# A change to a kernel

A Trainium2 kernel in raw Bass. Each change is traced through the code before it is run; then its result is given, and at the end why.

## The inputs

From the reference program:

~~~python
D_MODEL = 2048
BATCH = 1
SEQ = 256
DEPTH = 1
CTX_LEN = 256
GRID_W = 64
HEAD_DIM = 128
ATT_W = (3 * D_MODEL) // 4
N_Q_HEADS = ATT_W // HEAD_DIM
N_KV_HEADS = 4
Q_PER_KV = N_Q_HEADS // N_KV_HEADS
KV_W = N_KV_HEADS * HEAD_DIM
FNET_W = D_MODEL // 4
N_FNET_GROUPS = 4
FNET_GROUP = FNET_W // N_FNET_GROUPS
ROPE_THETA = 10000.0
ROPE_AXIS_DIM = HEAD_DIM // 2
ROPE_NFREQ = ROPE_AXIS_DIM // 2
Q_BLOCK = 128
EPS = 1e-6
OFF_Q = 0
OFF_K = OFF_Q + ATT_W
OFF_V = OFF_K + KV_W
OFF_ZA = OFF_V + KV_W
OFF_UB = OFF_ZA + ATT_W
OFF_ZB = OFF_UB + FNET_W
OFF_GA = OFF_ZB + FNET_W
OFF_GB = OFF_GA + D_MODEL
IN_W = OFF_GB + D_MODEL
R_ZA = 0
R_UB = OFF_UB - OFF_ZA
R_ZB = OFF_ZB - OFF_ZA
R_GA = OFF_GA - OFF_ZA
R_GB = OFF_GB - OFF_ZA
SB_HEADS = 16
SB_HEAD_DIM = 128
SB_BLOCK = 128
GDN_HEADS = 16
GDN_K_DIM = 128
GDN_V_DIM = 128
GDN_CONV = 4
GDN_CHUNK = 64
D_FF = -(-8 * D_MODEL // (3 * 256)) * 256
D_SB = SB_HEADS * SB_HEAD_DIM
D_GDN_K = GDN_HEADS * GDN_K_DIM
def setup_inputs(seed=0):
    out = dict(first_inputs(seed))
    for name, value in second_inputs(seed + 1).items():
        if name != "x":
            out[name + "_2"] = value
    return out
def setup_inputs(seed=0):
    import zlib
    import numpy as np
    out = dict(_drawn_inputs(seed))
    spreads = {}
    factors = {'ctx': 3.473,
     'b_ada': 8.0,
     'norm_g': 8.0,
     'q_norm_g': 8.0,
     'k_norm_g': 8.0,
     'final_g': 5.395,
     'b_mod_2': 2.756,
     'norm1_w_2': 8.0,
     'q_norm_w_2': 26.307,
     'k_norm_w_2': 28.749,
     'o_norm_w_2': 8.0,
     'norm2_w_2': 8.0}
    for name, (base, spread) in spreads.items():
        noise = np.random.default_rng([zlib.crc32(name.encode()), seed]).standard_normal(out[name].shape)
        drawn = base * np.exp(spread * noise) if base else spread * noise
        out[name] = __import__('jax').numpy.asarray(drawn.astype(out[name].dtype))
    for name, factor in factors.items():
        out[name] = (out[name] * factor).astype(out[name].dtype)
    return out
~~~

## The kernel

This version passes the check below. Parts that the changes do not touch are left out, as marked.

~~~python
from collections import deque
from contextlib import ExitStack
import numpy as np
import concourse.bass as bass
from concourse import mybir
ACT = mybir.ActivationFunctionType
ALU = mybir.AluOpType
AX = mybir.AxisListType
F32 = mybir.dt.float32
F32R = mybir.dt.float32r
BF16 = mybir.dt.bfloat16
I32 = mybir.dt.int32
EPS = 1e-6
QS = 128 ** -0.5
NR, NH, NL = 7, 5, 4
HEADS = 5
S_PLACE = (1, 7), (1, 7), (2, 7), (2, 15), (3, 7), (3, 11), (3, 15), (4, 11), (4, 15), (4, 15)
V_LATE, Z_LATE = 1, 1
R_Q, R_GATE, R_OUT, R_MIX, R_PROJ, R_FF = 1.08, 1.08, 1.05, 0.3, 1.0, 1.0
CALLS = 4
MARGIN = 0.2
AHEAD = 3
LOADS = 8
C_C, C_CC, C_C2, C_BADA, C_NG, C_FG, C_BMOD, C_N1, C_N2 = 0, 16, 32, 48, 96, 112, 128, 224, 240
C_QG, C_KG, C_QN, C_KN, C_ON, C_SEL, C_EPS, C_CONV = 256, 257, 258, 259, 260, 261, 263, 264
N_COLS = C_CONV + 192
M_SX, M_AX, M_SC, M_AC, M_GATE, M_MOD, M_A1, M_A2 = 0, 1, 2, 3, 4, 5, 11, 12
K_ID, K_ONE, K_CT, K_ST, K_DFT, K_CS = 0, 128, 256, 512, 768, 1792
N_K1 = 2048
K_TRI, K_TRII, K_MASK, K_M1, K_MNEG, K_SBM = 256, 384, 512, 896, 1024, 1280
N_K2 = 1408
class Count:
    def __init__(self, handle):
        self.handle, self.value = handle, 0
    def add(self, n, when):
        self.value += n
        return [(self, self.value, when)]
def expected(tokens):
    return max((t[2] for t in tokens), default=0.0)
class Queue:
    def __init__(self, done):
        self.ops, self.done, self.seen, self.time = [], done, {}, 0.0
    def wait(self, tokens):
        self.time = max(self.time, expected(tokens))
        for count, value, _ in tokens:
            if self.seen.get(count, 0) < value:
                self.seen[count] = value
                self.ops.append((count, value))
    def put(self, fn, needs, tell=True, cost=0.1):
        self.wait(needs)
        self.time += cost
        if not tell:
            self.ops.append(fn)
            return None
        count = self.done
        self.ops.append(lambda e: fn(e).then_inc(count.handle, 1))
        return count.add(1, self.time + 0.12)
    def mark(self):
        return [(self.done, self.done.value, self.time)]
    def play(self, e):
        for op in self.ops:
            if isinstance(op, tuple):
                e.wait_ge(op[0].handle, op[1])
            else:
                op(e)
class Store:
    def __init__(self, items, reserve=0):
        self.free = deque((x, []) for x in items)
        self.reserve = reserve
        self.leaving, self.left = [], []
    def take(self):
        while len(self.free) <= self.reserve:
            yield None
        return self.free.popleft()
    def give(self, item, tokens):
        to = self.left if any(item is x for x in self.leaving) else self.free
        to.append((item, tokens))
    def retire(self, items):
        self.leaving = items
        old, self.free = self.free, deque()
        for x in old:
            self.give(*x)
def block_kernel(nc, src, out):
    es = ExitStack()
    sem = lambda name: Count(es.enter_context(nc.semaphore(name)))
# ... lines 86 to 88 left out
    RAW = [place(f"raw{i}", [128, 1024], F32, at + 4096 * i) for i in range(NR)]
    at += 4096 * NR
    HI = [place(f"whi{i}", [128, 1024], F32R, at + 4096 * i) for i in range(NH)]
    at += 4096 * NH
    LO = [place(f"wlo{i}", [128, 1024], F32R, at + 4096 * i) for i in range(NL)]
    at += 4096 * NL
    a_h = at
    H = place("act_hi", [128, 2, 16, 256], F32R, at)
    at += 32768
    L = place("act_lo", [128, 2, 16, 256], F32R, at)
    at += 32768
    a_c = at
    XC = place("xc", [128, 16, 512], F32, a_c)
    KT = place("k_t", [128, 4, 512], F32, a_c)
    V = place("v_tok", [128, 4, 512], F32, a_c + 8192)
    PB = [place(f"prob{i}", [128, 2, 512], F32, a_c + 16384 + 4096 * i) for i in range(2)]
    PTB = [place(f"prob_t{i}", [128, 4, 256], F32, a_c + 24576 + 4096 * i) for i in range(2)]
    MH = place("m_hi", [128, 16, 256], F32R, a_c)
    ML = place("m_lo", [128, 16, 256], F32R, a_c + 16384)
    XS = place("xs", [128, 16, 256], F32, a_h + 16384)
    TX2 = [place(f"tx2_{i}", [128, 512], F32, a_c + 2048 * i) for i in range(4)]
    TX = [place(f"tx{i}", [128, 256], F32, a_c + 8192 + 1024 * i) for i in range(8)]
    MA = place("merge_a", [128, 16, 256], F32, a_c)
    OB = place("out_b", [128, 16, 256], F32, a_c + 16384)
    HR = place("h_res", [128, 16, 256], F32, a_c + 16384)
    FH = place("ff_hi", [128, 6, 256], F32R, a_c)
    FL = place("ff_lo", [128, 6, 256], F32R, a_c + 6144)
    at += 32768
    ACC = place("acc", [128, 2048], F32, at)
# ... lines 118 to 121 left out
    KB = place("kb", [128, 256], BF16, a_k + 1024 + 4 * (N_K2 - 256))
    at += 8192
    COLS = place("cols", [128, N_COLS], F32, at)
    at += 4 * N_COLS
    MOD = place("mod", [128, 16, 16], F32, at)
    at += 1024
    ONER = place("one_r", [128, 128], F32R, at + 384)
    CS = place("c_split", [128, 16, 4], F32R, at)
    CA = place("c_act", [128, 2, 16], F32, at + 256)
    TRIR = place("tri_r", [128, 128], F32R, at + 384 + 512)
    at += 384 + 1024
    BETA = place("beta", [128, 2, 16], F32, at)
    G = place("g", [128, 2, 16], F32, at + 128)
    GB = place("g_bias", [128, 3, 16], F32, at + 256)
    EA = place("ea", [128, 16], F32, at + 448)
    DTB = place("dtb", [128, 16], F32, at + 512)
    at += 576
    SM = [place(f"small{i}", [128, 8], F32, at + 32 * i) for i in range(32)]
# ... lines 140 to 143 left out
    def rounded(tile):
        return next(r for t, r in zip(T2 + TX2, T2R) if t is tile)
# ... lines 146 to 148 left out
    PS = [es.enter_context(nc.psum_tensor(f"ps{i}", [128, 512], F32)) for i in range(8)]
    spill = src["spill"]
    scratch = src["scratch"]
    PE, AC, DV, GP, SP = (Queue(sem(n)) for n in ("pe", "act", "dve", "pool", "sp"))
    raw_in = [sem(f"raw_in{i}") for i in range(NR)]
    banks = Store(PS)
# ... lines 155 to 160 left out
    ones = K1[:, K_ONE:K_ONE + 128]
    one = K1[:, K_ONE:K_ONE + 1]
    col = lambda i, n=1: COLS[:, i:i + n]
    eps = col(C_EPS)
    def k2(i, n=128):
        return K2[:, i - 256:i - 256 + n]
    def size(x):
        n = 1
        for d in x.shape[1:]:
            n *= d
        return n
    table = ["tanh"]
    def ln_table():
        if table[0] != "ln":
            table[0] = "ln"
            AC.put(lambda e: e.preload_act_table_set("natural_log_exp_and_others"), [], tell=False, cost=1.28)
    def act(o, i, func, needs, scale=1.0, bias=None, accum=None):
        kw = {"scale": scale}
        load = 0.0
        if func == ACT.Ln:
            ln_table()
        elif func == ACT.Tanh and table[0] != "tanh":
            table[0], load = "tanh", 1.28
        if bias is not None:
            kw["bias"] = bias
        if accum is not None:
            kw["accum_out"] = accum
        return AC.put(lambda e: e.activation(o, i, func, **kw), needs, cost=load + 0.08 + size(o) / 1200 + 0.09 * (not isinstance(scale, float)))
    def copy(o, i, needs, scale=1.0):
        return act(o, i, ACT.Copy, needs, scale=scale)
    def copy_v(o, i, needs):
        return DV.put(lambda e: e.tensor_copy(o, i), needs, cost=0.09 + size(o) * 0.00104)
    def tt(o, a, b, op, needs, q=None):
        return (q or DV).put(lambda e: e.tensor_tensor(o, a, b, op), needs, cost=(0.15 if q else 0.09) + size(o) * (0.0021 if q else 0.00104))
    def ts(o, a, s1, op0, needs, s2=None, op1=None, q=None):
        cost = (0.16 if q else 0.08) + size(o) * (0.0009 if q else 0.0008)
        if op1 is None:
            return (q or DV).put(lambda e: e.tensor_scalar(o, a, s1, None, op0), needs, cost=cost)
        return (q or DV).put(lambda e: e.tensor_scalar(o, a, s1, s2, op0, op1), needs, cost=cost)
    def stt(o, a, s, b, op0, op1, needs, accum=None):
        kw = {} if accum is None else {"accum_out": accum}
        return DV.put(lambda e: e.scalar_tensor_tensor(o, a, s, b, op0, op1, **kw), needs, cost=0.09 + size(o) * 0.00104)
    def mm(o, w, x, start, stop, needs=(), tell=False):
        cost = 2 * max(0.107, size(o) / 1200) if x.dtype == F32 else max(0.107, size(o) / 2400) + 0.003
        return PE.put(lambda e: e.matmul(o, w, x, start=start, stop=stop), needs, tell, cost)
    def flip(o, i, needs=(), tell=False):
        return PE.put(lambda e: e.transpose(o, i, ident), needs, tell, 0.109)
    def flip_blocks(o, i, needs):
        return DV.put(lambda e: e.transpose(o, i), needs, cost=0.09 + size(o) * 0.00104)
    def dma(o, i, count, needs=(), q=None):
        q = q or SP
        q.wait(needs)
        q.ops.append(lambda e: e.dma_start(o, i).then_inc(count.handle, 16))
        q.time += max(0.65, size(o) * 4 * 128 / 360e3)
        return count.add(16, q.time + 2.0)
    def lo_part(o, full, hi, needs):
        return tt(o, full, hi.bitcast(F32), ALU.subtract, needs)
    def split(kt, s, full, needs, scale=1.0):
        h, l = s[0](kt), s[1](kt)
        t = copy(h, full, needs, scale)
        if scale == 1.0:
            u = lo_part(l, full, h, needs + t)
        else:
            u = stt(l, full, scale, h.bitcast(F32), ALU.mult, ALU.subtract, needs + t)
        return t + u
    pair = lambda j: (lambda kt: H[:, j, kt, :], lambda kt: L[:, j, kt, :])
    U, W = pair(0), pair(1)
    def rsqrt_cols(y, v, t, needs):
        k = ts(y.bitcast(I32), v.bitcast(I32), -0.5, ALU.mult, needs, float(0x5F3759DF), ALU.add, q=GP)
        for _ in range(3):
            k = tt(t, y, y, ALU.mult, k, q=GP)
            k = tt(t, t, v, ALU.mult, k, q=GP)
            k = ts(t, t, -0.5, ALU.mult, k, 1.5, ALU.add, q=GP)
            k = tt(y, y, t, ALU.mult, k, q=GP)
        return k
    def rsqrt_apart(y, v, w, needs):
        k = act(y, v, ACT.Ln, needs)
        k = act(y, y, ACT.Exp, k, scale=-0.5)
        j = act(w, y, ACT.Square, k)
        yield j
        j = stt(w, v, -0.5, w, ALU.mult, ALU.mult, j)
        return stt(y, w, 1.5, y, ALU.add, ALU.mult, j + k)
    jobs = []
    def step():
        moved = False
        for j in list(jobs):
            if j[1] <= PE.time:
                try:
                    toks = next(j[0])
                    j[1] = expected(toks) + MARGIN if toks else PE.time
                    moved = moved or bool(toks)
                except StopIteration:
                    jobs.remove(j)
                    moved = True
        return moved
    def rest():
        if not step():
            later = [j[1] for j in jobs if j[1] > PE.time]
            if later:
                PE.time = min(later)
    def start(gen, n=0):
        for _ in range(n):
            next(gen)
        jobs.append([gen, 0.0])
    def result(gen):
        try:
            next(gen)
        except StopIteration as e:
            return e.value
    def settle():
        n = 0
        while jobs:
            rest()
            n += 1
            assert n < 9000, "jobs do not end"
    def grab_bank():
        n = 0
        while not banks.free:
            rest()
            n += 1
            assert n < 900, "no bank"
        return banks.free.popleft()
    banks.reserve = 1
# ... lines 284 to 286 left out
        def __init__(self, width, rhs, after, gate=None):
            self.width, self.rhs, self.after, self.gate = width, rhs, after, gate
            self.bank = None
    def add(item):
        stream.append(item)
    def gemm(name, weights, pieces, rhs, after, width=256, kt0=0, gate=None):
        u = Unit(width, rhs, after, gate)
        k = 0
        n = sum(pieces)
        for p in pieces:
            add({"kind": "G", "src": weights(k, p), "cols": 128 * p, "unit": u,
                 "kts": list(range(k, k + p)), "last": n - 1, "kt0": kt0})
            k += p
        return u
# ... lines 301 to 355 left out
    state = {}
    def piece(it):
        kind = it["kind"]
        if kind == "G":
            run_gemm(it)
        elif kind == "X":
            it["run"]()
        elif kind in "SBF":
            it["pe"](it)
        if kind in "GSBF":
            step()
    def ready(rhs, kt):
        n = 0
        while True:
            x = rhs(kt)
            if x[2] is not None:
                return x
            rest()
            n += 1
            assert n < 2000, "operand is never queued"
# ... lines 376 to 414 left out
    def together(units, weights, groups=((0, 4), (4, 4), (8, 4), (12, 4))):
        units = [Unit(*u) for u in units]
        out = []
        for k, n in groups:
            m = 2 if n == 4 else 3
            out.append([{"kind": "B", "src": weights(i, m, slice(128 * k, 128 * k + 128 * n)), "shape": m, "cols": 128 * m * n,
                         "pe": run_group, "units": units[i:i + m], "kts": range(k, k + n)} for i in range(0, len(units), m)])
        return out
    def run_group(it):
# ... lines 424 to 427 left out
        for u in it["units"]:
# ... lines 429 to 434 left out
            for kt in it["kts"]:
                xh, xl, needs = ready(u.rhs, kt)
                w = slice(at, at + 128)
                mm(o, hi[:, w], xl, kt == 0, False, needs + it["hi"])
                mm(o, hi[:, w], xh, False, False)
# ... lines 440 to 460 left out
    def first_loads():
        state["cols"] = dma(COLS[:, :], src["cols"], l_cols)
    def act_c():
        cols = state["cols"]
        big, _ = t1.free.popleft()
        toks = []
        for i, c in enumerate((C_C, C_CC, C_C2)):
            t = act(big[:, 16 * i:16 * i + 16], col(c, 16), ACT.Tanh, cols, scale=0.5)
            t = stt(big[:, 64 + 16 * i:80 + 16 * i], big[:, 16 * i:16 * i + 16], 1.0, col(c, 16), ALU.add, ALU.mult, t)
            f = big[:, 128 + 16 * i:144 + 16 * i]
            t = ts(f, big[:, 64 + 16 * i:80 + 16 * i], 0.5, ALU.mult, t)
            if i < 2:
                h = CS[:, :, 2 * i]
                a = copy(h, f, t)
                toks += a + lo_part(CS[:, :, 2 * i + 1], f, h, a + t)
            if i != 1:
                j = 0 if i == 0 else 1
                toks += copy(CA[:, j, :], f, t)
        state["c_act"] = toks
        t1.give(big, toks)
    GROUPS = ((0, 2), (2, 2), (4, 4), (8, 4), (12, 4))
    def s_pe(it):
        sec, j, kts = it["sec"], it["j"], it["kts"]
        c = 128 * GROUPS[j][1]
        if kts[0] == 0:
            state["rows", sec], free = grab_bank()
            PE.wait(free)
            PE.wait(state["c_act"])
        b = state["rows", sec]
        n = it["n"]
        PE.wait(it["hi"])
        last = None
        for x, w in ((0, HI[n % NH]), (1, LO[n % NL])):
            if x:
                PE.wait(it["lo"])
            for k, kt in enumerate(kts):
                last = mm(b[0:4, 0:c], CS[:, kt, :], w[:, c * k:c * k + c], kt == 0 and x == 0, kt == 15 and x == 1,
                          tell=(kt == kts[-1] and x == 1))
        pe_free[("hi", n)] = pe_free[("lo", n)] = last
        if kts[-1] == 15:
            start(s_cols(j, sec, b, last))
    def s_cols(j, sec, bank, tok):
# ... lines 503 to 507 left out
        for b in range(n):
            last = mm(bank[:, 2 * b:2 * b + 2], rows[0:4, 128 * b:128 * b + 128], COLS[0:4, C_SEL:C_SEL + 2], True, True, t,
                      tell=b == n - 1)
        t2.give(rows, last)
        toks = []
        for s in range(2):
            bias = col(C_BADA + 16 * (1 - sec) + k, n)
            i = bank[:, 0:2 * n].rearrange("p (b s) -> p s b", s=2)[:, s, :]
            slot = (M_AX, M_SX)[sec] + 2 * s
            o = MOD[:, slot, k:k + n]
            t = tt(o, i, bias, ALU.add, last)
            toks += t
            if sec == 0:
                toks += stt(o, o, 1.0, col(C_NG + k, n), ALU.add, ALU.mult, t)
        banks.give(bank, toks)
        state["mod", sec, j] = toks
        if sec == 1:
            start(h_group(j))
    def squares():
        bank, f = yield from banks.take()
        for kt in range(16):
            sq, g = yield from t2.take()
            x = XC[:, kt, :]
            if kt % 2:
                t = tt(sq[:, :], x, x, ALU.mult, state["xc"][kt // 4] + g)
            else:
                t = act(sq[:, :], x, ACT.Square, state["xc"][kt // 4] + g)
            t = mm(bank[:, :], ones, sq[:, :], kt == 0, kt == 15, t + f + state["k1"], tell=True)
            t2.give(sq, t)
        state["squares"] = bank, t
    def norm_in():
        bank, t = state["squares"]
# ... lines 540 to 550 left out
    def tiles_of(j):
        return range(GROUPS[j][0], sum(GROUPS[j]))
    def scale_x(j):
        y, r = state["r_in"]
        for kt in tiles_of(j):
            state["xr", kt] = tt(XC[:, kt, :], XC[:, kt, :], y[:, :], ALU.mult, r, q=GP)
        if j == len(GROUPS) - 1:
            t2.give(y, state["xr", 15])
# ... lines 559 to 580 left out
    def rhs_u(kt):
        return H[:, 0, kt, :], L[:, 0, kt, :], operand.get(("u", kt))
    def rhs_w(kt):
        return H[:, 1, kt, :], L[:, 1, kt, :], operand.get(("w", kt))
    def rhs_both(kt):
        return H[:, :, kt, :], L[:, :, kt, :], operand.get(("u", kt))
    kv_tok = {}
    def swap_halves(o, i, count, needs):
        dma(o[0:64, :], i[64:128, :], count, needs)
        return dma(o[64:128, :], i[0:64, :], count)
    def k_job(kv, bank, tok):
        sq, f = yield from t2.take()
# ... lines 593 to 600 left out
        bank, f = yield from banks.take()
# ... lines 602 to 630 left out
        bank, f = yield from banks.take()
# ... lines 632 to 639 left out
    def silu_job(key, bank, tok):
        w, f = yield from t1.take()
        a = act(w[:, 0:256], bank[:, 0:256], ACT.Tanh, tok + f, scale=0.5)
        a = stt(w[:, 0:256], w[:, 0:256], 1.0, bank[:, 0:256], ALU.add, ALU.mult, a)
        banks.give(bank, a)
        gate_tile[key] = w, a
    def q_job(h, bank, tok):
        kv = h // 3
        sq, f = yield from t1.take()
# ... lines 649 to 656 left out
        bank, f = yield from banks.take()
# ... lines 658 to 715 left out
        bank, f = yield from banks.take()
# ... lines 717 to 731 left out
        bank, f = yield from banks.take()
# ... lines 733 to 742 left out
        bank, f = yield from banks.take()
# ... lines 744 to 757 left out
    def tanh_job(key, bank, tok):
        w, f = yield from t1.take()
        a = act(w[:, 0:256], bank[:, 0:256], ACT.Tanh, tok + f, scale=0.5)
        banks.give(bank, a)
        gate_tile[key] = w, a
    def gated_job(key, bank, tok, done):
        while key not in gate_tile:
            yield None
        w, a = gate_tile.pop(key)
        a = stt(w[:, 0:256], w[:, 0:256], 1.0, bank[:, 0:256], ALU.add, ALU.mult, tok + a)
        banks.give(bank, a)
        done(w, a)
    def merge1_a(n):
        def done(w, a):
            gate_tile["ya", n] = w, a
        return done
    M_pair = (lambda kt: MH[:, kt, :], lambda kt: ML[:, kt, :])
    def merge1_b(n):
        def done(w, a):
            x, b = gate_tile.pop(("ya", n))
            t = tt(w[:, 0:256], w[:, 0:256], x[:, 0:256], ALU.add, a + b)
            t1.give(x, t)
            operand["m", n] = split(n, M_pair, w[:, 0:256], t + state["attn_done"], 0.5)
            t1.give(w, operand["m", n])
        return done
    def rhs_m(kt):
        return MH[:, kt, :], ML[:, kt, :], operand.get(("m", kt))
    def rhs_p(kt):
        return H[:, 1, kt, :], L[:, 1, kt, :], operand.get(("w", kt))
    def out1_job(n, bank, tok):
        x = XS[:, n, :]
        t = stt(x, bank[:, 0:256], MOD[:, M_GATE, n:n + 1], x, ALU.mult, ALU.add, tok + state["xs_in"] + state["sec", M_GATE])
        banks.give(bank, t)
        sq, f = yield from t2.take()
        a = act(sq[:, 0:256], x, ACT.Square, t + f)
        b = act(sq[:, 256:512], x, ACT.Square, t, scale=col(C_FG + n))
        if n == 0:
            state["sum"], f = yield from t2.take()
            k = copy_v(state["sum"][:, :], sq[:, :], a + b + f)
        elif n < 15:
            while ("sum", n - 1) not in state:
                yield None
            k = tt(state["sum"][:, :], state["sum"][:, :], sq[:, :], ALU.add, a + b + state["sum", n - 1])
        else:
            state["sq"], state["sum", n] = sq, a + b
            return
        state["sum", n] = k
        t2.give(sq, k)
    def boundary1():
        settle()
        for n in range(16):
            del operand["u", n]
        acc, sq = state["sum"], state["sq"]
        bank, f = grab_bank()
        mm(bank[:, :], ones, acc[:, :], True, False, state["sum", 14] + f)
        t = mm(bank[:, :], ones, sq[:, :], False, True, state["sum", 15], tell=True)
        take = lambda s: s.free.popleft()
        v, fv = take(t2)
        y, fy = take(t2)
        w, fw = take(t2)
        v2, y2, w2_ = v[:, 256:512], y[:, 256:512], w[:, 256:512]
        k = ts(v2, bank[:, 0:256], EPS / 2048, ALU.mult, t + fv, EPS * EPS, ALU.add)
        k = stt(v2, bank[:, 256:512], 1.0 / 2048, v2, ALU.mult, ALU.add, k)
        root = rsqrt_apart(y2, v2, w2_, k + fy + fw)
        next(root)
        k = ts(v[:, 0:256], bank[:, 0:256], 1.0 / 2048, ALU.mult, t, EPS, ALU.add)
        banks.give(bank, k)
        s1, s0 = state["sec", M_MOD + 1], state["sec", M_MOD]
        a1 = MOD[:, M_A1, :]
        j = stt(a1, MOD[:, M_MOD + 1, :], 1.0, col(C_N1, 16), ALU.add, ALU.mult, s1)
        j = tt(a1, a1, col(C_FG, 16), ALU.mult, j)
        t2.give(acc, t)
        t2.give(sq, t)
        r2 = result(root)
        start(u1_job(v, y, w, k, r2 + j + s0), 8)
    def u1_job(v, y, w, kv, needs):
        yield from operands(U, "u", XS, M_A1, M_MOD, y[:, 256:512], needs)
        r1 = yield from rsqrt_apart(y[:, 0:256], v[:, 0:256], w[:, 0:256], kv)
        t2.give(v, r1)
        t2.give(w, r1)
        yield from x2_job(y, r1, operand["u", 15])
    def operands(pair, name, x, a, b, r, needs):
        late = None
        for n in range(17):
            if n < 16:
                u, f = yield from t1.take()
                t = stt(u[:, :], x[:, n, :], MOD[:, a, n:n + 1], r, ALU.mult, ALU.mult, needs + f)
                h = act(pair[0](n), u[:, :], ACT.Identity, t, bias=MOD[:, b, n:n + 1])
            if late:
                n_, u_, h_ = late
                l = stt(pair[1](n_), u_[:, :], MOD[:, b, n_:n_ + 1], pair[0](n_).bitcast(F32), ALU.add, ALU.subtract, h_)
                t1.give(u_, l)
                operand[name, n_] = h_ + l
                yield None
            late = n, u, h
    def x2_job(y, r1, last):
        toks = last
        for n in range(16):
            x = XS[:, n, :]
            toks = stt(x, x, col(C_FG + n), y[:, 0:256], ALU.mult, ALU.mult, r1 + last)
            if n % 2:
                yield None
        t2.give(y, toks)
        state["spilled"] = dma(spill, XS[:, :, :], l_spill, toks)
    def m_sum(it):
        n = it["n"]
        b = []
        for c in range(2):
            bank, f = grab_bank()
            w = slice(512 * c, 512 * c + 512)
            mm(bank[:, :], ONER[:, :], HI[n % NH][:, w], True, False, f + it["hi"] + state["one_r"])
            t = mm(bank[:, :], ONER[:, :], LO[n % NL][:, w], False, True, it["lo"], tell=True)
            b.append((bank, t))
        pe_free["hi", n] = pe_free["lo", n] = t
        start(m_keep(it["slot"], 8 * it["half"], it["bias"], b))
    def m_keep(slot, at, bias, b):
        d, f = yield from t2.take()
        for c in range(2):
# ... lines 876 to 887 left out
    def m_items():
        secs = [(M_GATE, 0, C_BADA + 32, lambda kt, h: src["w_ada"][128 * kt:128 * kt + 128, 4096 + 1024 * h:5120 + 1024 * h])]
        for s in range(6):
            secs.append((M_MOD + s, 1, C_BMOD + 16 * s,
                         lambda kt, h, s=s: src["w_mod"][128 * kt:128 * kt + 128, 2048 * s + 1024 * h:2048 * s + 1024 * h + 1024]))
        for slot, vec, bias, w in secs:
            for kt in range(16):
                for half in range(2):
                    yield {"kind": "M", "src": w(kt, half), "cols": 1024, "vec": vec, "kt": kt, "half": half}
            for half in range(2):
                yield {"kind": "F", "pe": m_sum, "slot": slot, "half": half, "bias": bias}
    m_next = m_items()
    m_credit = [0.0]
    def ms(rate):
        m_credit[0] += rate
        while m_credit[0] >= 1:
            m_credit[0] -= 1
            it = next(m_next, None)
            if it:
                add(it)
    w1 = src["w1"]
    tile1 = lambda n: lambda k, p: w1[n, :, 128 * k:128 * k + 128 * p]
    def load_first():
        state["k1"] = dma(K1[:, 0:256], src["k1"][:, 0:256], l_k1)
        state["xc"] = [dma(XC[:, 4 * i:4 * i + 4, :], src["xc"][:, 4 * i:4 * i + 4, :], l_xc[i]) for i in range(4)]
        state["one_r"] = copy(ONER[:, :], ones, state["k1"])
    def load_k1():
        state["k1"] = dma(K1[:, 256:], src["k1"][:, 256:], l_k1)
# ... lines 916 to 922 left out
    def s_group(j):
        k, n = GROUPS[j]
        c, m = 128 * n, 8 // n
        return [{"kind": "S", "src": w_ada[:, kt:kt + m, off:off + c], "shape": m, "cols": 1024, "pe": s_pe, "sec": sec, "j": j,
                 "kts": range(kt, kt + m)} for sec, off in ((0, 2048 + 128 * k), (1, 128 * k)) for kt in range(0, 16, m)]
# ... lines 928 to 938 left out
    HALVES = (8, 8)
    for i in range(2):
        gemm(f"v{i}", tile1(18 + i), HALVES, rhs_both, lambda b, t, i=i: start(v_job(2 + i, b, t)), width=512)
        ms(R_Q)
    for h in range(12):
        gemm(f"q{h}", tile1(h), HALVES, rhs_u, lambda b, t, h=h: start(q_job(h, b, t)))
        ms(R_Q)
        gemm(f"za{h}", tile1(20 + h), HALVES, rhs_u, lambda b, t, h=h: start(silu_job(("za", h), b, t)))
        ms(R_Q)
    for g in range(4):
        gemm(f"ub{g}", tile1(32 + g), HALVES, rhs_u, lambda b, t, g=g: start(fourier_job(g, b, t)))
        ms(R_Q)
        gemm(f"zb{g}", tile1(36 + g), HALVES, rhs_u, lambda b, t, g=g: start(silu_job(("zb", g), b, t)))
        ms(R_Q)
    tile_p = lambda n: lambda k, p: src["w_proj"][n, :, 128 * k:128 * k + 128 * p]
    tile_pb = lambda n: lambda k, p: src["w_proj"][n, :, 128 * (12 + k):128 * (12 + k) + 128 * p]
    def gates1(n):
        gemm(f"ga{n}", tile1(40 + n), HALVES, rhs_u, lambda b, t, n=n: start(tanh_job(("ga", n), b, t)))
        ms(R_GATE)
        gemm(f"gb{n}", tile1(56 + n), HALVES, rhs_u, lambda b, t, n=n: start(tanh_job(("gb", n), b, t)))
        ms(R_GATE)
    def projs1(n):
        gemm(f"pa{n}", tile_p(n), (6, 6), rhs_p, lambda b, t, n=n: start(gated_job(("ga", n), b, t, merge1_a(n))))
        ms(R_GATE)
        gemm(f"pb{n}", tile_pb(n), (4,), rhs_p, lambda b, t, n=n: start(gated_job(("gb", n), b, t, merge1_b(n))), kt0=12)
    for n in range(2):
# ... lines 965 to 969 left out
    def reload_x():
        settle()
        v = src["xc"].rearrange("p k (s t) -> p k s t", s=2)
        needs = state["p_last"]
        state["xs_in"] = dma(XS[:, :, :], v[:, :, 0, :], l_misc, needs)
    def last_proj():
        state["p_last"] = PE.mark()
        reload_x()
    add({"kind": "X", "run": last_proj})
    tile_o = lambda w: lambda n: lambda k, p: src[w][n, :, 128 * k:128 * k + 128 * p]
    add({"kind": "X", "run": ln_table})
    for n in range(16):
        gemm(f"out{n}", tile_o("w_out")(n), HALVES, rhs_m, lambda b, t, n=n: start(out1_job(n, b, t)))
        ms(R_OUT)
    def load_k2():
        needs = state["fourier_done"] + state["attn_done"]
        t = dma(K2[:, :], src["k2"], l_k2, needs)
        dma(EA[:, :], src["a_log"].to_broadcast([128, 16]), l_k2)
        t = dma(DTB[:, :], src["dt_bias"].to_broadcast([128, 16]), l_k2)
        a = copy(KB[:, 0:128], ident, t)
        b = copy(KB[:, 128:256], k2(K_SBM), t)
        b = copy(TRIR[:, :], k2(K_TRI), t)
        c = act(EA[:, :], EA[:, :], ACT.Exp, t)
        state["k2"] = t + b + c
    def more_tiles():
        free = PE.mark()
        for x in TX:
            t1.give(x, free)
        for x in TX2:
            t2.give(x, free)
    def sb_q(h, bank, tok):
        sq, f = yield from t1.take()
        s = act(sq[:, :], bank[:, 0:256], ACT.Square, tok + f)
        yield s
        b2, f = yield from banks.take()
        t = mm(b2[:, 0:256], ones, sq[:, :], True, True, s + f, tell=True)
        v = ts(sq[:, :], b2[:, 0:256], 1.0 / 128, ALU.mult, t, EPS, ALU.add)
        banks.give(b2, v)
        y, f = yield from t1.take()
        w, f2 = yield from t1.take()
        r = yield from rsqrt_apart(y[:, :], sq[:, :], w[:, :], v + f + f2)
        t1.give(sq, r)
        q = stt(w[:, :], bank[:, 0:256], col(C_QN), y[:, :], ALU.mult, ALU.mult, r)
        banks.give(bank, q)
        t1.give(y, q)
        gate_tile["qn", h] = w, q
    def sb_k(h, bank, tok):
        sq, f = yield from t1.take()
        kg, f2 = yield from t1.take()
        s = act(sq[:, :], bank[:, 0:256], ACT.Square, tok + f)
        c = copy(kg[:, :], bank[:, 0:256], f2, scale=col(C_KN))
        banks.give(bank, c)
        yield s
# ... lines 1023 to 1026 left out
        sm, f = yield from small.take()
        k = ts(sm[:, 0:2], b2[:, 0:2], 1.0 / 128, ALU.mult, t + f, EPS, ALU.add)
        banks.give(b2, k)
        t1.give(sq, t)
        r = rsqrt_cols(sm[:, 2:4], sm[:, 0:2], sm[:, 4:6], k)
        r = ts(sm[:, 2:4], sm[:, 2:4], QS, ALU.mult, r, q=GP)
        gate_tile["kg", h] = kg, c
        gate_tile["rk", h] = sm, r
    def sb_v(h, bank, tok):
        vt, f = yield from t1.take()
        c = copy(vt[:, :], bank[:, 0:256], tok + f)
        banks.give(bank, c)
        yield c
        b2, f = yield from banks.take()
        PE.wait(f + c)
        flip(b2[:, 0:128], vt[:, 0:128])
        t = flip(b2[:, 128:256], vt[:, 128:256], tell=True)
        c = copy(vt[:, :], b2[:, 0:256], t)
        banks.give(b2, c)
        gate_tile["vt", h] = vt, c
# ... lines 1047 to 1052 left out
        bank, f = yield from banks.take()
# ... lines 1054 to 1082 left out
        bank, f = yield from banks.take()
# ... lines 1084 to 1094 left out
        bank, f = yield from banks.take()
# ... lines 1096 to 1107 left out
        bank, f = grab_bank()
# ... lines 1109 to 1123 left out
        bank, f = yield from banks.take()
# ... lines 1125 to 1146 left out
        bank, f = yield from banks.take()
# ... lines 1148 to 1187 left out
                gate_tile["sq", h] = th, a
# ... lines 1189 to 1195 left out
    def both(x):
        return x.rearrange("p (a t) -> p a t", a=2)
    def two(x):
        return x.unsqueeze(1).to_broadcast([128, 2, x.shape[1]])
# ... lines 1200 to 1239 left out
    def gdn_main(h):
# ... lines 1241 to 1254 left out
        while ("sq", h) not in gate_tile or ("kq", 1, h) not in state:
            yield None
        kq, _ = state.pop(("kq", h))
        sq, tq = gate_tile.pop(("sq", h))
# ... lines 1259 to 1293 left out
        bank, f = yield from banks.take()
# ... lines 1295 to 1307 left out
        bank, f = yield from banks.take()
# ... lines 1309 to 1316 left out
        bank, f = yield from banks.take()
# ... lines 1318 to 1321 left out
        bank, f = yield from banks.take()
# ... lines 1323 to 1326 left out
        bank, f = yield from banks.take()
# ... lines 1328 to 1333 left out
        bank, f = yield from banks.take()
# ... lines 1335 to 1341 left out
        for i in range(2):
            a = act(u[:, 128 * i:128 * i + 128], bank[:, 128 * i:128 * i + 128], ACT.Square, t + k + c, accum=so[:, i:i + 1])
        f2c, vc, wc, yc = s2[:, 2:4], s2[:, 4:6], s2[:, 6:8], s1[:, 2:4]
        k = tt(f2c, fq, fq, ALU.mult, a + tr, q=GP)
        k = tt(vc, f2c, so, ALU.mult, k, q=GP)
        k = ts(vc, vc, 1.0 / 128, ALU.mult, k, EPS, ALU.add, q=GP)
        k = rsqrt_cols(yc, vc, wc, k)
        k = tt(yc, yc, fq, ALU.mult, k, q=GP)
        yield k
        for i in range(2):
            c = copy(u[:, 128 * i:128 * i + 128], bank[:, 128 * i:128 * i + 128], k + a, scale=yc[:, i:i + 1])
        banks.give(bank, c)
        small.give(s1, c)
        small.give(s2, c)
        while ("z", h) not in gate_tile:
            yield None
        z, tz = gate_tile.pop(("z", h))
        yield c + tz
        bank, f = yield from banks.take()
        PE.wait(f + c)
        flip(bank[:, 0:128], u[:, 0:128])
        t = flip(bank[:, 128:256], u[:, 128:256], tell=True)
        t1.give(u, t)
        k = stt(OB[:, h, :], bank[:, 0:256], MOD[:, 13, 0:1], z[:, :], ALU.mult, ALU.mult, t + tz + state["on"])
        banks.give(bank, k)
        t1.give(z, k)
        state["ob", h] = k
    def ob_job():
        for h in range(16):
            while ("ob", h) not in state:
                yield None
            operand["ob", h] = split(h, W, OB[:, h, :], state["ob", h] + state["pa_done"])
            yield operand["ob", h]
    def pa_job(n, bank, tok):
        while ("ga2", n) not in gate_tile:
            yield None
# ... lines 1378 to 1387 left out
    def pb_job(n, bank, tok):
        while ("gb2", n) not in gate_tile:
            yield None
        w, a = gate_tile.pop(("gb2", n))
        a = stt(w[:, :], w[:, :], 1.0, bank[:, 0:256], ALU.add, ALU.mult, tok + a)
        banks.give(bank, a)
        a = tt(MA[:, n, :], MA[:, n, :], w[:, :], ALU.add, a + state["ma", n])
        t1.give(w, a)
        while "u_done" not in state:
            yield None
        operand["m2", n] = split(n, U, MA[:, n, :], a + state["u_done"], 0.5)
    def rhs_oa(kt):
        return H[:, 1, kt, :], L[:, 1, kt, :], operand.get(("oa", kt))
    def rhs_ob(kt):
        return H[:, 1, kt, :], L[:, 1, kt, :], operand.get(("ob", kt))
    def rhs_m2(kt):
        return H[:, 0, kt, :], L[:, 0, kt, :], operand.get(("m2", kt))
    def rhs_u2(kt):
        return H[:, 1, kt, :], L[:, 1, kt, :], operand.get(("u2", kt))
    def reload_h():
        n = 0
        while ("ob", 15) not in operand:
            rest()
            n += 1
            assert n < 2000, "operand is never made"
        needs = [t for h in range(16) for t in operand["ob", h]]
        state["h_in"] = dma(HR[:, :, :], spill, l_spill, needs + state["spilled"])
    def out2_job(n, bank, tok):
        x = HR[:, n, :]
        t = stt(x, bank[:, 0:256], MOD[:, M_MOD + 2, n:n + 1], x, ALU.mult, ALU.add, tok + state["h_in"] + state["sec", M_MOD + 2])
        banks.give(bank, t)
        sq, f = yield from t1.take()
        a = act(sq[:, :], x, ACT.Square, t + f)
        if n == 0:
            state["sum2"], f = yield from t1.take()
# ... lines 1423 to 1429 left out
            return
        state["sum2", n] = k
        t1.give(sq, k)
    def boundary2():
        settle()
        acc, sq = state["sum2"], state["sq2"]
        bank, f = grab_bank()
        mm(bank[:, 0:256], ones, acc[:, :], True, False, state["sum2", 14] + f)
        t = mm(bank[:, 0:256], ones, sq[:, :], False, True, state["sum2", 15], tell=True)
        t1.give(sq, t)
        y, fy = t1.free.popleft()
        w, fw = t1.free.popleft()
        k = ts(acc[:, :], bank[:, 0:256], 1.0 / 2048, ALU.mult, t, EPS, ALU.add)
        banks.give(bank, k)
        root = rsqrt_apart(y[:, :], acc[:, :], w[:, :], k + fy + fw)
        next(root)
        k = stt(MOD[:, M_A2, :], MOD[:, M_MOD + 4, :], 1.0, col(C_N2, 16), ALU.add, ALU.mult, state["sec", M_MOD + 4])
        r = result(root)
        t1.give(acc, r)
        t1.give(w, r)
        start(u2_job(y, r + k + state["sec", M_MOD + 3]), 8)
    def u2_job(y, needs):
        yield from operands(W, "u2", HR, M_A2, M_MOD + 3, y[:, :], needs)
        t1.give(y, operand["u2", 15])
    ff_hi = lambda kt: H[:, 0, kt, :] if kt < 16 else FH[:, kt - 16, :]
    ff_lo = lambda kt: L[:, 0, kt, :] if kt < 16 else FL[:, kt - 16, :]
    def up_job(half, i, bank, tok):
        while ("wg", half, i) not in gate_tile:
            yield None
        w, a = gate_tile.pop(("wg", half, i))
        a = tt(w[:, :], w[:, :], bank[:, 0:256], ALU.mult, tok + a)
        banks.give(bank, a)
        operand["ff", half, i] = split(i, (ff_hi, ff_lo), w[:, :], a + state.get("down", []), 0.5)
        t1.give(w, operand["ff", half, i])
    def down_job(half, n, bank, tok):
        x = HR[:, n, :]
        g = MOD[:, M_MOD + 5, n:n + 1]
        if half == 0:
            k = stt(x, bank[:, 0:256], g, x, ALU.mult, ALU.add, tok + state["sec", M_MOD + 5])
            banks.give(bank, k)
            state["down", n] = k
# ... lines 1471 to 1475 left out
        banks.give(bank, k)
        cnt, fc = yield from swaps.take()
        d = dma(out[128 * n:128 * n + 128, :], o[:, :], cnt, k + fc)
        swaps.give(cnt, d)
        t1.give(o, d)
        state.setdefault("stored", []).extend(d)
    l_gc = sem("l_gc")
    w2 = src["w2"]
    tile2 = lambda n: lambda k, p: w2[n, :, 128 * k:128 * k + 128 * p]
    def enter2():
        load_k2()
        more_tiles()
        state["on"] = ts(MOD[:, 13, 0:1], col(C_ON), 0.5, ALU.mult, [])
    add({"kind": "X", "run": boundary1})
    add({"kind": "X", "run": enter2})
    def gate_a(n):
        gemm(f"ga{n}", tile2(112 + n), HALVES, rhs_u, lambda b, t, n=n: start(tanh_job(("ga2", n), b, t)))
        ms(R_PROJ)
    def proj_a(n):
        def after(b, t, n=n):
            start(pa_job(n, b, t))
            if n == 15:
                state["pa_done"] = t
                start(ob_job())
        gemm(f"pa{n}", tile_o("p_a")(n), HALVES, rhs_oa, after)
        ms(R_PROJ)
    def stick(h, x):
        def after(b, t, h=h, x=x):
            start((sb_q, sb_k, sb_v)[x](h, b, t))
            if x == 2:
                start(sb_main(h))
        if h == 0 and x < 2:
            return 256, rhs_u, after
        if h < 16:
            gemm(f"{'qkv'[x]}a{h}", tile2(16 * x + h), HALVES, rhs_u, after)
            ms(R_MIX)
    def delta(h, x):
        if not 0 <= h < 16:
            return
        if x == 3:
            gemm(f"zb{h}", tile2(96 + h), HALVES, rhs_u, lambda b, t, h=h: start(silu_job(("z", h), b, t)))
            ms(R_MIX)
            return
        def after(b, t, h=h, x=x):
            start(conv_job(h, x, b, t))
            if x == 0:
                start(gdn_main(h))
        if h == 0 and x < 2:
            return 256, rhs_u, after
        gemm(f"{'qkv'[x]}b{h}", tile2(48 + 16 * x + h), HALVES, rhs_u, after,
             gate=(lambda h=h: h < HEADS or ("ob", h - HEADS) in state) if x == 0 else None)
        ms(R_MIX)
    first = together([stick(0, 0), stick(0, 1), delta(0, 0), delta(0, 1)],
                     lambda i, m, w: w2[24 * i:24 * i + 17:16, :, w].rearrange("u p c -> p u c"))
    for j in range(4):
        stream.extend(first[j])
    add({"kind": "B", "src": src["w_ba"], "cols": 512, "pe": ba_pe})
    for h in range(16 + max(V_LATE, Z_LATE)):
        if h > 0:
# ... lines 1535 to 1541 left out
    def retire_tiles():
        t1.retire(TX)
        t2.retire(TX2)
    add({"kind": "X", "run": retire_tiles})
    LEAD = 5
# ... lines 1547 to 1552 left out
    def gate_b(n):
        def after(b, t, n=n):
            start(tanh_job(("gb2", n), b, t))
            if n == 15:
                state["u_done"] = t
        gemm(f"gb{n}", tile2(128 + n), HALVES, rhs_u, after)
        ms(R_PROJ)
    def proj_b(n):
        gemm(f"pb{n}", tile_o("p_b")(n), HALVES, rhs_ob, lambda b, t, n=n: start(pb_job(n, b, t)))
        ms(R_PROJ)
    LEAD = 6
# ... lines 1564 to 1578 left out
    def feed(half, i, x):
        def after(b, t):
            start((up_job if x else lambda half, i, b, t: silu_job(("wg", half, i), b, t))(half, i, b, t))
        if half == 0 and i < 2:
            return 256, rhs_u2, after
        gemm(f"w{'gu'[x]}{half}_{i}", tile_o(("w_gate", "w_up")[x])(22 * half + i), HALVES, rhs_u2, after)
        ms(R_FF)
# ... lines 1586 to 1602 left out
        def _(e):
            PE.play(e)
        @block.scalar
        def _(e):
            AC.play(e)
        @block.vector
        def _(e):
            DV.play(e)
        @block.gpsimd
        def _(e):
            GP.play(e)
        @block.sync
        def _(e):
            SP.play(e)
    es.close()
def _constants():
    f = np.float32
    k1 = np.zeros((128, N_K1), f)
    k1[:, K_ID:K_ID + 128] = np.eye(128)
    k1[:, K_ONE:K_ONE + 128] = 1
    inv = 10000.0 ** (-np.arange(32) / 32)
    pos = np.stack([np.repeat(np.arange(4.0), 64), np.tile(np.arange(64.0), 4)])
    ang = (pos[:, None, :] * inv[None, :, None]).reshape(64, 256)
    k1[:, K_CT:K_CT + 256] = np.concatenate([np.cos(ang), np.cos(ang)])
    k1[:, K_ST:K_ST + 256] = np.concatenate([-np.sin(ang), np.sin(ang)])
    a = 2 * np.pi * (np.outer(np.arange(256), np.arange(256)) % 256) / 256
    for i in range(2):
        k1[:, K_DFT + 512 * i:K_DFT + 512 * i + 256] = np.cos(a)[128 * i:128 * i + 128]
        k1[:, K_DFT + 512 * i + 256:K_DFT + 512 * i + 512] = -np.sin(a)[128 * i:128 * i + 128]
    b = 2 * np.pi * (np.outer(np.arange(128), np.arange(128)) % 128) / 128
    s = 0.5 / np.sqrt(256 * 128)
    k1[:, K_CS:K_CS + 128] = np.cos(b) * s
    k1[:, K_CS + 128:K_CS + 256] = np.sin(b) * s
    k2 = np.zeros((128, N_K2 - 256), f)
    i, j = np.meshgrid(np.arange(128), np.arange(128), indexing="ij")
    put = lambda at, x: k2.__setitem__((slice(None), slice(at - 256, at - 256 + x.shape[1])), x)
    put(K_TRI, i > j)
    put(K_TRII, i <= j)
    for n, s in enumerate((2, 4, 8, 16, 32, 64)):
        put(K_MASK + 64 * n, ((i // s % 2 == 0) & (j // s == i // s + 1))[:, np.arange(128) // s % 2 == 1])
    put(K_M1, (i % 2 == 1) & (j == i - 1))
    put(K_MNEG, np.concatenate([np.where(i > j, f(-1e30), f(0)), np.zeros((128, 128), f)], 1))
    put(K_SBM, np.where(i >= j, f(-1e30), f(0)))
    return k1, k2
def _lay_out(x):
# ... lines 1648 to 1669 left out
    d["xc"] = np.ascontiguousarray(np.concatenate([fm(x["x"]), fm(x["ctx"])], 2))
    cols = np.zeros((128, N_COLS), np.float32)
    def put(at, a):
        cols[:, at:at + a.shape[1]] = a
    for at, n in ((C_C, "c"), (C_CC, "c_ctx"), (C_C2, "c_2"), (C_BADA, "b_ada"), (C_NG, "norm_g"), (C_FG, "final_g"),
                  (C_BMOD, "b_mod_2"), (C_N1, "norm1_w_2"), (C_N2, "norm2_w_2"), (C_QN, "q_norm_w_2"), (C_KN, "k_norm_w_2"),
                  (C_ON, "o_norm_w_2")):
        put(at, vec(x[n].reshape(-1)))
    put(C_QG, x["q_norm_g"].reshape(128, 1)[perm])
    put(C_KG, x["k_norm_g"].reshape(128, 1)[perm])
    put(C_CONV, x["conv_w_2"][0].reshape(4, 48, 128).transpose(2, 1, 0).reshape(128, 192))
    cols[0:4, C_SEL:C_SEL + 2] = [[1, 0], [1, 0], [0, 1], [0, 1]]
    cols[:, C_EPS] = EPS
    d["cols"] = cols
    d["k1"], d["k2"] = _constants()
    return d
def kernel(**inputs):
    import concourse.bacc as bacc
    from concourse.bass_utils import run_bass_kernel_spmd
    x = {k: np.asarray(v) for k, v in inputs.items()}
    arrays = _lay_out(x)
    nc = bacc.Bacc("TRN2", target_bir_lowering=False, num_devices=1)
    src = {k: nc.dram_tensor("in_" + k, v.shape, F32, kind="ExternalInput").ap() for k, v in arrays.items()}
    src["spill"] = nc.dram_tensor("spill", (128, 16, 256), F32).ap()
    src["scratch"] = nc.dram_tensor("scratch", (16, 256), F32).ap()
    out = nc.dram_tensor("out_0_dram", (2048, 256), F32, kind="ExternalOutput").ap()
# ... lines 1696 to 1699 left out
~~~

## The check

Each version is built for the chip and then run in the instruction-level simulator with its race detector on. The run must end, and the outputs must be finite and agree with the reference within bounds. A version can fail by a data race, a semaphore race, a deadlock, NaN or inf, wrong values, a read of memory that it has not written, or a refusal by the build. The simulator fills memory that was never written with NaN and refuses most reads of bytes that still belong to an earlier tile. The race detector takes semaphore waits and drains, with what follows from them, as order. Queue order serves between TensorE's matmuls and transposes, except in the row-tile case below; on another engine it does not order a compute instruction's write after an earlier compute instruction's read, whatever the distance. It also counts as data races, when nothing orders them, two engines on one PSUM bank and 32-partition quadrant, reads included; two matmuls from different row tiles of one tiling mode into one bank and quadrant; and two Pool instructions in which different Q7 cores both read or both write the same 16 partitions, the cores being counted from each operand's start partition. A wait on an engine's compute instruction covers its earlier compute instructions. Most reads of SBUF or PSUM bytes last written under another tensor's name are refused, padding included.

## Change 1, to the kernel above

~~~diff
--- before.py
+++ after.py
@@ -16,15 +16,15 @@
 HEADS = 5
 S_PLACE = (1, 7), (1, 7), (2, 7), (2, 15), (3, 7), (3, 11), (3, 15), (4, 11), (4, 15), (4, 15)
 V_LATE, Z_LATE = 1, 1
-R_Q, R_GATE, R_OUT, R_MIX, R_PROJ, R_FF = 1.08, 1.08, 1.05, 0.3, 1.0, 1.0
+R_Q, R_GATE, R_OUT, R_MIX, R_PROJ, R_FF = 1.08, 1.08, 1.0, 0.3, 1.0, 1.0
 CALLS = 4
 MARGIN = 0.2
 AHEAD = 3
 LOADS = 8
 C_C, C_CC, C_C2, C_BADA, C_NG, C_FG, C_BMOD, C_N1, C_N2 = 0, 16, 32, 48, 96, 112, 128, 224, 240
-C_QG, C_KG, C_QN, C_KN, C_ON, C_SEL, C_EPS, C_CONV = 256, 257, 258, 259, 260, 261, 263, 264
+C_QG, C_KG, C_QN, C_KN, C_ON, C_SEL, C_EPS, C_E2, C_CONV = 256, 257, 258, 259, 260, 261, 263, 264, 272
 N_COLS = C_CONV + 192
-M_SX, M_AX, M_SC, M_AC, M_GATE, M_MOD, M_A1, M_A2 = 0, 1, 2, 3, 4, 5, 11, 12
+M_SX, M_AX, M_SC, M_AC, M_GATE, M_MOD, M_A1, M_A2, M_ON, M_FG = 0, 1, 2, 3, 4, 5, 11, 12, 13, 14
 K_ID, K_ONE, K_CT, K_ST, K_DFT, K_CS = 0, 128, 256, 512, 768, 1792
 N_K1 = 2048
 K_TRI, K_TRII, K_MASK, K_M1, K_MNEG, K_SBM = 256, 384, 512, 896, 1024, 1280
@@ -234,7 +234,8 @@
             k = tt(y, y, t, ALU.mult, k, q=GP)
         return k
     def rsqrt_apart(y, v, w, needs):
-        k = act(y, v, ACT.Ln, needs)
+        return rsqrt_from(y, v, w, act(y, v, ACT.Ln, needs))
+    def rsqrt_from(y, v, w, k):
         k = act(y, y, ACT.Exp, k, scale=-0.5)
         j = act(w, y, ACT.Square, k)
         yield j
@@ -477,6 +478,8 @@
                 j = 0 if i == 0 else 1
                 toks += copy(CA[:, j, :], f, t)
         state["c_act"] = toks
+        t = tt(MOD[:, M_FG, :], col(C_FG, 16), col(C_FG, 16), ALU.mult, cols)
+        ts(MOD[:, M_FG, :], MOD[:, M_FG, :], EPS, ALU.add, t)
         t1.give(big, toks)
     GROUPS = ((0, 2), (2, 2), (4, 4), (8, 4), (12, 4))
     def s_pe(it):
@@ -790,7 +793,7 @@
         banks.give(bank, t)
         sq, f = yield from t2.take()
         a = act(sq[:, 0:256], x, ACT.Square, t + f)
-        b = act(sq[:, 256:512], x, ACT.Square, t, scale=col(C_FG + n))
+        b = copy(sq[:, 256:512], sq[:, 0:256], a, scale=MOD[:, M_FG, n:n + 1])
         if n == 0:
             state["sum"], f = yield from t2.take()
             k = copy_v(state["sum"][:, :], sq[:, :], a + b + f)
@@ -809,19 +812,23 @@
             del operand["u", n]
         acc, sq = state["sum"], state["sq"]
         bank, f = grab_bank()
-        mm(bank[:, :], ones, acc[:, :], True, False, state["sum", 14] + f)
-        t = mm(bank[:, :], ones, sq[:, :], False, True, state["sum", 15], tell=True)
+        other, fo = grab_bank()
         take = lambda s: s.free.popleft()
         v, fv = take(t2)
         y, fy = take(t2)
         w, fw = take(t2)
-        v2, y2, w2_ = v[:, 256:512], y[:, 256:512], w[:, 256:512]
-        k = ts(v2, bank[:, 0:256], EPS / 2048, ALU.mult, t + fv, EPS * EPS, ALU.add)
-        k = stt(v2, bank[:, 256:512], 1.0 / 2048, v2, ALU.mult, ALU.add, k)
-        root = rsqrt_apart(y2, v2, w2_, k + fy + fw)
+        m1, m2 = (slice(256 * i, 256 * i + 256) for i in range(2))
+        mm(bank[:, m2], ones, acc[:, m2], True, False, state["sum", 14] + f)
+        tn = mm(bank[:, m2], ones, sq[:, m2], False, True, state["sum", 15], tell=True)
+        mm(other[:, m1], ones, acc[:, m1], True, False, fo)
+        t = mm(other[:, m1], ones, sq[:, m1], False, True, tell=True)
+        k = act(y[:, m2], bank[:, m2], ACT.Ln, tn + fy, scale=1.0 / 2048, bias=col(C_E2))
+        j = ts(v[:, m2], bank[:, m2], 1.0 / 2048, ALU.mult, k + fv, EPS * EPS, ALU.add)
+        banks.give(bank, j)
+        root = rsqrt_from(y[:, m2], v[:, m2], w[:, m2], k + j + fw)
         next(root)
-        k = ts(v[:, 0:256], bank[:, 0:256], 1.0 / 2048, ALU.mult, t, EPS, ALU.add)
-        banks.give(bank, k)
+        k = ts(v[:, m1], other[:, m1], 1.0 / 2048, ALU.mult, t, EPS, ALU.add)
+        banks.give(other, k)
         s1, s0 = state["sec", M_MOD + 1], state["sec", M_MOD]
         a1 = MOD[:, M_A1, :]
         j = stt(a1, MOD[:, M_MOD + 1, :], 1.0, col(C_N1, 16), ALU.add, ALU.mult, s1)
@@ -980,7 +987,8 @@
     add({"kind": "X", "run": ln_table})
     for n in range(16):
         gemm(f"out{n}", tile_o("w_out")(n), HALVES, rhs_m, lambda b, t, n=n: start(out1_job(n, b, t)))
-        ms(R_OUT)
+        if n < 14:
+            ms(R_OUT)
     def load_k2():
         needs = state["fourier_done"] + state["attn_done"]
         t = dma(K2[:, :], src["k2"], l_k2, needs)
@@ -1362,7 +1370,7 @@
         flip(bank[:, 0:128], u[:, 0:128])
         t = flip(bank[:, 128:256], u[:, 128:256], tell=True)
         t1.give(u, t)
-        k = stt(OB[:, h, :], bank[:, 0:256], MOD[:, 13, 0:1], z[:, :], ALU.mult, ALU.mult, t + tz + state["on"])
+        k = stt(OB[:, h, :], bank[:, 0:256], MOD[:, M_ON, 0:1], z[:, :], ALU.mult, ALU.mult, t + tz + state["on"])
         banks.give(bank, k)
         t1.give(z, k)
         state["ob", h] = k
@@ -1439,9 +1447,10 @@
         t1.give(sq, t)
         y, fy = t1.free.popleft()
         w, fw = t1.free.popleft()
-        k = ts(acc[:, :], bank[:, 0:256], 1.0 / 2048, ALU.mult, t, EPS, ALU.add)
+        j = act(y[:, :], bank[:, 0:256], ACT.Ln, t + fy, scale=1.0 / 2048, bias=eps)
+        k = ts(acc[:, :], bank[:, 0:256], 1.0 / 2048, ALU.mult, j, EPS, ALU.add)
         banks.give(bank, k)
-        root = rsqrt_apart(y[:, :], acc[:, :], w[:, :], k + fy + fw)
+        root = rsqrt_from(y[:, :], acc[:, :], w[:, :], j + k + fw)
         next(root)
         k = stt(MOD[:, M_A2, :], MOD[:, M_MOD + 4, :], 1.0, col(C_N2, 16), ALU.add, ALU.mult, state["sec", M_MOD + 4])
         r = result(root)
@@ -1485,7 +1494,7 @@
     def enter2():
         load_k2()
         more_tiles()
-        state["on"] = ts(MOD[:, 13, 0:1], col(C_ON), 0.5, ALU.mult, [])
+        state["on"] = ts(MOD[:, M_ON, 0:1], col(C_ON), 0.5, ALU.mult, [])
     add({"kind": "X", "run": boundary1})
     add({"kind": "X", "run": enter2})
     def gate_a(n):
@@ -1679,7 +1688,7 @@
     put(C_KG, x["k_norm_g"].reshape(128, 1)[perm])
     put(C_CONV, x["conv_w_2"][0].reshape(4, 48, 128).transpose(2, 1, 0).reshape(128, 192))
     cols[0:4, C_SEL:C_SEL + 2] = [[1, 0], [1, 0], [0, 1], [0, 1]]
-    cols[:, C_EPS] = EPS
+    cols[:, C_EPS], cols[:, C_E2] = EPS, EPS * EPS
     d["cols"] = cols
     d["k1"], d["k2"] = _constants()
     return d
~~~

### Trace

1. The diff, hunk by hunk.
- Constants: `R_OUT` 1.05 → 1.0. `C_E2` = 264 is new; `C_CONV` 264 → 272, so `N_COLS` 456 → 464. `M_ON` = 13 and `M_FG` = 14 name `MOD` slots.
- `rsqrt_apart` is split; `rsqrt_from` takes the Ln token.
- `act_c`: two new VectorE writes of `MOD[:, 14, :]`; the second token is dropped.
- `out1_job`: `b` becomes a ScalarE copy of `sq[:, 0:256]` scaled by `MOD[:, 14, n]`.
- `boundary1`: two PSUM banks, four matmuls, a ScalarE Ln read of `bank[:, 256:512]`.
- Out loop: `ms(R_OUT)` only for n < 14.
- `gdn_main`, `enter2`: 13 renamed `M_ON`.
- `boundary2`: Ln read directly from PSUM, before the VectorE read.
- Host: column 264 = `EPS * EPS`.

2. Layout. `COLS` grows by 8 × 4 = 32 bytes; later tensors move by 32, keeping alignment to 32. `put(C_CONV, ...)` fills 272..463, column 264 lies outside it, and `dma(COLS[:, :], ...)` writes all columns. `MOD` is `[128, 16, 16]`, so slot 14 is in bounds. Printed slots in use: 0–4, 5–10 (`M_MOD + s`), 11, 12, 13. Other uses of slot 14 or of a literal conv column would sit in `m_keep` and `conv_job`, which are left out. The SBUF total cannot be formed from the printed lines.

3. `rsqrt_apart` is no longer a generator: does `yield from rsqrt_apart(...)` still work? It queues the Ln and returns the generator `rsqrt_from(...)`, which `yield from` and `next` accept. In `u1_job` and `sb_q` the call is evaluated where the old body began, so ScalarE queue order is unchanged.

4. Writes of `MOD[:, 14, :]`. `tt` waits on `cols`, the DMA of `COLS`; both SBUF inputs start at partition 0. The in-place `ts` waits on `t`, which closes the same-engine read-after-write. Both go through `DV.put` with `tell=True`, so both increment the `dve` semaphore even though the token is dropped.

5. Is the ScalarE read of `MOD[:, 14, n]` ordered after that `ts`? `b` waits on `a`, and `a` waits on `t + f`, where `t` is the VectorE `stt` of `out1_job`. `act_c` produces `state["c_act"]`, which `s_pe` needs at the first modulation matmul, so its `ts` was queued on VectorE far earlier than any `out1_job`. The check states that a wait on an engine's compute instruction covers its earlier compute instructions. ScalarE's wait on `t` therefore covers the dropped token, for n = 0, 7 and 15 alike.

6. `b` in `sq`. It reads `sq[:, 0:256]` after waiting on `a`. It writes `sq[:, 256:512]`; the tile's free tokens `f` were awaited on the same queue before `a`. A Copy with a pointer scale is legal here: `sb_k` builds `copy(..., scale=col(C_KN))` through the same `act`, and the Trainium skill, "ScalarE: Activation LUTs", allows per-partition pointer scales. Consumers wait on `a + b`.

7. Values in `boundary1`. Old: v2 = S2/2048 + EPS·S1/2048 + EPS², with S1 = Σx², S2 = Σ(g·x)². New: the second half holds x²·(g² + EPS), whose sum is S2 + EPS·S1, so sum/2048 + EPS² is the same quantity. The Ln computes ln(bank/2048 + col 264), the same argument as `v[:, m2]`. In fp32, g² + 1e-6 with g near 5.4 rounds to within one ulp, a relative error near 1e-7.

8. Matmul order. First: `bank[:, 256:512]` from `acc`, start, waits `("sum", 14) + f`. Second: from `sq`, waits `("sum", 15)` = `a + b`, giving `tn`. Third and fourth write `other[:, 0:256]`, waiting on `fo`; their inputs `acc` and `sq` were already awaited on TensorE. Each group opens with `start=True` in its own bank, so neither clears the other's written-bits. The readers touch only the 256 columns written. `t2.give(acc, t)` and `t2.give(sq, t)` use the fourth matmul, the last reader.

9. Two engines on `bank`? ScalarE's Ln waits on `tn`. VectorE's `j` waits on `k + fv`, so it starts after the Ln, and `banks.give(bank, j)` releases after both. The third and fourth matmuls run beside the Ln but on `other`, a different bank. `other` has one reader, the `ts` waiting on `t`. The Trainium skill, "PSUM — Partial Sum Buffer", warns that read against read collides too; the `k` in `j`'s needs closes that.

10. Tiles `v`, `y`, `w`. The Ln waits on `fy`; Exp waits on `k + j + fw`; Square writes `w[:, m2]` after it. `ts(v[:, m1], ...)` lacks `fv`, but VectorE waited on `fv` before `j`, earlier in its queue. The first tail `stt` reads `v[:, m2]` after Square, which follows the wait on `j`. In `u1_job`, the first-half Ln waits on `kv` = the new `k`. Three pops from `t2` as before. After `settle()` no job holds a bank, so two `grab_bank()` calls should succeed; the prefetching code in `flow` is left out.

11. Table. `act` calls `ln_table()` for Ln as before; `bias=col(C_E2)` is an SBUF fp32 column, loaded long before and awaited by ScalarE in `act_c` through `cols`.

12. `boundary2`. `j` = Ln of bank/2048 + `eps`, waits `t + fy`. `k` writes `acc` and reads the bank after `j`, which itself followed `t`, the matmul after the one reading `acc`; that write-after-read is closed transitively. `banks.give(bank, k)` covers both readers. Exp waits on `j + k + fw`. The argument equals the old one.

13. The `ms` schedule: do the modulation sections still arrive in time? `m_items` yields 7 × 34 = 238 items. The out loop added credit 16 × 1.05 = 16.8; now 14 × 1.0 = 14, about 3 fewer before `boundary1`. `boundary1` needs `state["sec", 5]` and `["sec", 6]`: gate plus two sections, 102 items. Printed credits before the out loop: 2 + 24 + 8 calls of `R_Q` and, if `gates1` and `projs1` run for all 16, 48 calls of `R_GATE`: 82 × 1.08 = 88.56. New total 102.56, so 102 items: exactly enough. Old total 105.36. Lines 928–938 and 965–969 are left out and may add credit. The last item, `m_sum` for section 6, would be added after `out13`, and `settle()` finishes its `m_keep`.

14. Later sections. Section 7 (136 items) is needed by `out2_job`, sections 8 and 9 (204) by `boundary2`, section 10 (238) by `down_job`. They shift about 3 items later. The mix phase gives roughly 108 × 0.3 ≈ 32, and four projection loops 64, reaching near 199 before the out2 loop, whose `ms` calls are left out. A shortage could raise a `KeyError` at build; the printed lines neither show one nor exclude it.

15. Weighing. No printed line gives a certain fault. The riskiest new access is ScalarE's read of `MOD[:, M_FG, n:n + 1]` with its writer's token dropped; it is closed by `a = act(sq[:, 0:256], x, ACT.Square, t + f)`, whose VectorE token `t` is later than the `ts`. The new PSUM reads are serialized by `k + fv` and by `j`. The remaining possible fault is the tight credit count of steps 13–14. The forecast is a pass.

Verdict before the run: it passes the check (chance of passing: 82 in 100).

### Result

The version passed the check.

## Why change 1 passed

A near version failed with a data race:

~~~text
PsumBankConflict: PSUM bank conflict (core 0): DVE READ(ps0) and the earlier PE WRITE(ps0) both use PSUM bank 0, partitions 0-31, and nothing orders them: the earlier instruction is PE instruction #5624 and engine DVE is only synchronized with PE instructions through #5622.
Prior Instruction I-6466 :  PE Matmult out=[dt.float32@ps0_set:[[512, 128], [1, 256]]] in=[dt.float32@t2_2_143_set:[[512, 128], [1, 256]], dt.float32@k1_95_set+128:[[2048, 128], [1, 128]]] start_tensor_calc=False stop_tensor_calc=True tile_size=(128, 128) tile_position=(0, 0)  update:S[pe]++1
[cut]
~~~

From that version to this one:

~~~diff
--- before.py
+++ after.py
@@ -813,4 +813,5 @@
         acc, sq = state["sum"], state["sq"]
         bank, f = grab_bank()
+        other, fo = grab_bank()
         take = lambda s: s.free.popleft()
         v, fv = take(t2)
@@ -819,13 +820,14 @@
         m1, m2 = (slice(256 * i, 256 * i + 256) for i in range(2))
         mm(bank[:, m2], ones, acc[:, m2], True, False, state["sum", 14] + f)
-        t2_ = mm(bank[:, m2], ones, sq[:, m2], False, True, state["sum", 15], tell=True)
-        mm(bank[:, m1], ones, acc[:, m1], True, False)
-        t = mm(bank[:, m1], ones, sq[:, m1], False, True, tell=True)
-        k = act(y[:, m2], bank[:, m2], ACT.Ln, t2_ + fy, scale=1.0 / 2048, bias=col(C_E2))
-        j = ts(v[:, m2], bank[:, m2], 1.0 / 2048, ALU.mult, t2_ + fv, EPS * EPS, ALU.add)
+        tn = mm(bank[:, m2], ones, sq[:, m2], False, True, state["sum", 15], tell=True)
+        mm(other[:, m1], ones, acc[:, m1], True, False, fo)
+        t = mm(other[:, m1], ones, sq[:, m1], False, True, tell=True)
+        k = act(y[:, m2], bank[:, m2], ACT.Ln, tn + fy, scale=1.0 / 2048, bias=col(C_E2))
+        j = ts(v[:, m2], bank[:, m2], 1.0 / 2048, ALU.mult, k + fv, EPS * EPS, ALU.add)
+        banks.give(bank, j)
         root = rsqrt_from(y[:, m2], v[:, m2], w[:, m2], k + j + fw)
         next(root)
-        k = ts(v[:, m1], bank[:, m1], 1.0 / 2048, ALU.mult, t, EPS, ALU.add)
-        banks.give(bank, k)
+        k = ts(v[:, m1], other[:, m1], 1.0 / 2048, ALU.mult, t, EPS, ALU.add)
+        banks.give(other, k)
         s1, s0 = state["sec", M_MOD + 1], state["sec", M_MOD]
         a1 = MOD[:, M_A1, :]
@@ -1447,6 +1449,6 @@
         w, fw = t1.free.popleft()
         j = act(y[:, :], bank[:, 0:256], ACT.Ln, t + fy, scale=1.0 / 2048, bias=eps)
-        k = ts(acc[:, :], bank[:, 0:256], 1.0 / 2048, ALU.mult, t, EPS, ALU.add)
-        banks.give(bank, j + k)
+        k = ts(acc[:, :], bank[:, 0:256], 1.0 / 2048, ALU.mult, j, EPS, ALU.add)
+        banks.give(bank, k)
         root = rsqrt_from(y[:, :], acc[:, :], w[:, :], j + k + fw)
         next(root)
~~~

The fragile place is the PSUM traffic in `boundary1`. The Trainium skill, "PSUM — Partial Sum Buffer", states the rule: two engines may not use one bank and quadrant at once, even on disjoint columns or as two readers.

In the near version both sums shared `bank`. VectorE's `ts(v[:, m2], bank[:, m2], ..., t2_ + fv, ...)` waited only for the second matmul, while the third and fourth still wrote `bank[:, m1]`. The message matches: a DVE read of ps0 synchronized through PE #5622, against PE #5624, a 256-column `stop_tensor_calc=True` write at offset 0, two instructions later. The reading instruction is cut from the message; of the two VectorE reads of `bank` in the printed lines, only `j` waits on `t2_` and not on `t`, so it is the reader.

The passing version sends the first-half group to `other`, so nothing writes `bank` after `tn`. `j` waits on `k + fv`, ordering it after ScalarE's Ln read. The kernel before the change had one 512-column group and only VectorE readers behind `t`.

`boundary2` now waits on `j` instead of `t`; the unordered ScalarE/VectorE reads there in the near version appear in no message, so that fault is not run in isolation. By the skill page, such collisions on trn2 give status 1004 and wrong reads.

The trace in hindsight. Step 9 decided it: the later matmuls go to `other`, and `k + fv` serializes the two readers of `bank`; step 12 covered `boundary2`. Steps 13–14 rested on left-out lines: the count 82 × 1.08 + 14 = 102.56 assumes sixteen `gates1`/`projs1` trips, and "roughly 108 × 0.3" counts 46 `ms(R_MIX)` calls in `stick` and 62 in `delta`, which assumes that the left-out loop visits every head and part. Steps 2 (slot 14, SBUF total) and 10 (two free banks) also leaned on unprinted code. The pass settles those doubts for the build and simulator: enough `ms` credit, space, and a second bank.

To carry over. When a change splits a PSUM sum so that one part is read early, or adds a reader on a second engine, check each bank for matmuls still writing other columns and for two readers not chained by a wait.
